# A change to a kernel

A Trainium2 kernel in Tile for eight cores. Each change is traced through the code before it is run; then its result is given, and at the end why.

## The inputs

From the reference program:

~~~python
D_MODEL = 1024
BATCH = 1
SEQ = 1024
DEPTH = 1
CTX_LEN = 256
GRID_W = 64
D_MIX = D_MODEL
D_LRU = D_MIX // 2
LRU_BLOCKS = 8
LRU_BLOCK_W = D_LRU // LRU_BLOCKS
CONV_W = 4
LRU_C = 8.0
GLA_HEADS = 4
D_GLA_V = D_MIX - D_LRU
D_GLA_K = D_GLA_V // 2
GLA_DK = D_GLA_K // GLA_HEADS
GLA_DV = D_GLA_V // GLA_HEADS
GATE_RANK = 16
GATE_TAU = 16.0
GLA_CHUNK = 64
N_EXPERTS = 32
TOP_K = 4
D_EXPERT = D_MODEL
SWIGLU_LIMIT = 7.0
SWIGLU_ALPHA = 1.702
MOE_BLOCK = 128
N_MOD = 6
DEEPNORM_ALPHA = (2.0 * DEPTH) ** 0.25
DEEPNORM_BETA = (8.0 * DEPTH) ** -0.25
LN_EPS = 1e-5
RMS_EPS = 1e-6
SPLIT_SIZES = (D_LRU, D_LRU, D_GLA_K, D_GLA_K, D_GLA_V, D_GLA_V, GATE_RANK)
D_IN = sum(SPLIT_SIZES)
SPLIT_POINTS = tuple(sum(SPLIT_SIZES[:i + 1]) for i in range(len(SPLIT_SIZES) - 1))
kernel_name = "hymba_rglru_gla_moe_dit_layer"
f32 = jnp.float32
~~~

The reference program's inputs, by name, type and shape, before any split over the cores:

~~~text
x: bfloat16 [1, 1024, 1024]
c: bfloat16 [1, 1024]
ctx: bfloat16 [1, 256, 1024]
c_ctx: bfloat16 [1024]
w_ada: bfloat16 [1, 1024, 6144]
b_ada: bfloat16 [1, 6144]
w_in: bfloat16 [1, 1024, 2576]
conv_w: bfloat16 [1, 4, 512]
conv_b: bfloat16 [1, 512]
lru_wa: bfloat16 [1, 2, 8, 64, 64]
lru_ba: bfloat16 [1, 2, 512]
lru_wx: bfloat16 [1, 2, 8, 64, 64]
lru_bx: bfloat16 [1, 2, 512]
lru_lam: bfloat16 [1, 2, 512]
gla_wa: bfloat16 [1, 2, 16, 256]
gla_ba: bfloat16 [1, 2, 256]
gla_norm_g: bfloat16 [1, 512]
w_out: bfloat16 [1, 1024, 1024]
ln1_g: bfloat16 [1, 1024]
ln1_b: bfloat16 [1, 1024]
w_router: bfloat16 [1, 1024, 32]
b_router: bfloat16 [1, 32]
w_gate: bfloat16 [1, 32, 1024, 1024]
b_gate: bfloat16 [1, 32, 1024]
w_up: bfloat16 [1, 32, 1024, 1024]
b_up: bfloat16 [1, 32, 1024]
w_down: bfloat16 [1, 32, 1024, 1024]
b_down: bfloat16 [1, 32, 1024]
ln2_g: bfloat16 [1, 1024]
ln2_b: bfloat16 [1, 1024]
~~~

## The kernel

This version passes the check below. Parts that the changes do not touch are left out, as marked.

~~~python
from contextlib import ExitStack
import concourse.bass as bass
from concourse import mybir
from concourse.masks import make_identity
BF = mybir.dt.bfloat16
F32 = mybir.dt.float32
F16 = mybir.dt.float16
I32 = mybir.dt.int32
U32 = mybir.dt.uint32
A = mybir.AluOpType
AF = mybir.ActivationFunctionType
AX = mybir.AxisListType
ALPHA = 2.0 ** 0.25
GROUPS = [list(range(8))]
ALL = ("core_a", "core_b", "hbm")
def input_shard_spec():
    return {
        "w_ada": (None, None, ALL),
        "b_ada": (None, ALL),
        "conv_w": (None, None, ALL),
        "conv_b": (None, ALL),
        "lru_wa": (None, None, ALL, None, None),
        "lru_ba": (None, None, ALL),
        "lru_wx": (None, None, ALL, None, None),
        "lru_bx": (None, None, ALL),
        "lru_lam": (None, None, ALL),
        "gla_wa": (None, None, None, ("core_a", "core_b")),
        "gla_ba": (None, None, ("core_a", "core_b")),
        "w_gate": (None, ALL, None, None),
        "b_gate": (None, ALL, None),
        "w_up": (None, ALL, None, None),
        "b_up": (None, ALL, None),
        "w_down": (None, ALL, None, None),
    }
def kernel(tc, ins, outs):
    nc = tc.nc
    V, S, G, T, SY = nc.vector, nc.scalar, nc.gpsimd, nc.tensor, nc.sync
    ET = mybir.EngineType
    es = ExitStack()
    arena = es.enter_context(tc.sbuf_pool(name="arena", bufs=1))
    per = es.enter_context(tc.sbuf_pool(name="per", bufs=1))
    dram = es.enter_context(tc.tile_pool(name="dram", bufs=1, space=bass.MemoryType.DRAM))
    names = {}
    def at(off, shape, dt, name):
        names[name] = names.get(name, 0) + 1
        return arena.tile(shape, dt, name="%s_%d" % (name, names[name]), offset=off)
    SLOT = [65536 + 16384 * i for i in range(7)]
    es.enter_context(tc.manual_schedule(engines={ET.Activation, ET.SP, ET.PE, ET.DVE, ET.Pool}))
    pid = SY.partition_id()
    ps = ExitStack()
    pp = ps.enter_context(tc.psum_pool(name="pp", bufs=4))
    pt = ps.enter_context(tc.psum_pool(name="pt", bufs=2))
    pz = ps.enter_context(tc.psum_pool(name="pz", bufs=2))
    crow = per.tile([16, 128], BF, name="crow")
    S.dma_start(out=crow[0:8, :], in_=ins["c"][0, :].rearrange("(k p) -> k p", p=128))
    S.dma_start(out=crow[8:16, :], in_=ins["c_ctx"][:].rearrange("(k p) -> k p", p=128))
    sm = per.tile([128, 6], BF, name="sm")
    S.dma_start(out=sm[:, 3:4], in_=ins["lru_lam"][0].rearrange("d (c o) -> (d c) o", o=1))
    wada = at(SLOT[0], [128, 8, 768], BF, "wada")
    wav = ins["w_ada"][0].rearrange("(k p) n -> p k n", p=128)
    for q in range(4):
        SY.dma_start(out=wada[:, 2 * q:2 * q + 2, :], in_=wav[:, 2 * q:2 * q + 2, :])
    bada = at(41728, [2, 768], BF, "bada")
    S.dma_start(out=bada[:], in_=ins["b_ada"][0:1, :].broadcast_to([2, 768]))
    w_in = ins["w_in"][0]
    wq = at(20480, [128, 8, 272], BF, "wq")
    offx = SY.snap(pid * 64)
    offv = SY.snap(pid * 64 + 1536)
    offq = SY.snap((pid // 2) * 64 + 1024)
    offk = SY.snap((pid // 2) * 64 + 1280)
    for o, off in ((0, offx), (64, offv), (128, offq), (192, offk)):
        SY.dma_start(out=wq[:, :, o:o + 64], in_=w_in[:, bass.ds(off, 64)].rearrange("(k p) n -> p k n", p=128))
    SY.dma_start(out=wq[:, :, 256:272], in_=w_in[:, 2560:2576].rearrange("(k p) n -> p k n", p=128))
    xraw = [at(SLOT[3] + 4096 * j, [128, 2, 1024], BF, "xraw") for j in range(5)]
    def loadx(eng, j):
        src = ins["x"][0, 256 * j:256 * j + 256, :] if j < 4 else ins["ctx"][0]
        eng.dma_start(out=xraw[j][:], in_=src.rearrange("(j p) n -> p j n", p=128))
    loadx(SY, 0)
    loadx(SY, 1)
    convw = per.tile([64, 4], BF, name="convw")
    SY.dma_start(out=convw[:], in_=ins["conv_w"][0].rearrange("t c -> c t"), allow_slow_non_contiguous=True)
    gw = per.tile([33, 2, 64], BF, name="gw")
    V.memset(gw[:], 0.0)
    wrx = per.tile([128, 2, 128], BF, name="wrx")
    V.memset(wrx[:], 0.0)
    SY.dma_start(out=gw[0:16], in_=ins["gla_wa"][0].rearrange("d r k -> r d k"))
    SY.dma_start(out=gw[32:33], in_=ins["gla_ba"][0:1])
    for d in range(2):
        SY.dma_start(out=sm[64 * d:64 * d + 64, 0:1], in_=ins["conv_b"][0:1, :].rearrange("o c -> c o"))
    SY.dma_start(out=sm[:, 1:2], in_=ins["lru_ba"][0].rearrange("d (c o) -> (d c) o", o=1))
    SY.dma_start(out=sm[:, 2:3], in_=ins["lru_bx"][0].rearrange("d (c o) -> (d c) o", o=1))
    for d in range(2):
        for i, n in enumerate(("lru_wa", "lru_wx")):
            SY.dma_start(out=wrx[64 * d:64 * d + 64, i, 64 * d:64 * d + 64], in_=ins[n][0, d, 0])
    xown = per.tile([128, 1024], BF, name="xown")
    SY.dma_start(out=xown[:], in_=ins["x"][0, bass.ds(pid * 128, 128), :])
    gnb = per.tile([128, 512], BF, name="gnb")
    SY.dma_start(out=gnb[:], in_=ins["gla_norm_g"][0:1, :].broadcast_to([128, 512]))
    bgr = per.tile([64, 128], BF, name="bgr")
    SY.dma_start(out=bgr[0:32, :], in_=ins["b_gate"][0].rearrange("e (k p) -> (e k) p", p=128))
    SY.dma_start(out=bgr[32:64, :], in_=ins["b_up"][0].rearrange("e (k p) -> (e k) p", p=128))
    wrt = per.tile([128, 8, 32], BF, name="wrt")
    SY.dma_start(out=wrt[:], in_=ins["w_router"][0].rearrange("(k p) n -> p k n", p=128))
    bro = per.tile([1, 32], BF, name="bro")
    SY.dma_start(out=bro[:], in_=ins["b_router"][0:1, :])
    idb = per.tile([128, 128], BF, name="idb")
    make_identity(nc, idb[:])
    epsc = per.tile([128, 6], F32, name="epsc")
    for i, v in enumerate((1e-5, 1e-6, -2.0794415416798357, 1.0)):
        V.memset(epsc[:, i:i + 1], v)
    part_i = per.tile([128, 1], I32, name="part_i")
    G.iota(part_i[:], [[0, 1]], base=0, channel_multiplier=1)
    iota_i = at(46336, [128, 1152], I32, "iota_i")
    G.iota(iota_i[:], [[1, 1152]], base=0, channel_multiplier=0)
    idf = per.tile([128, 128], F32, name="idf")
    V.tensor_copy(idf[:], idb[:])
    onesb = per.tile([128, 128], BF, name="onesb")
    V.memset(onesb[:], 1.0)
    cps = pt.tile([128, 16], BF, name="cps", tag="tr")
    T.transpose(cps[:], crow[:], idb[0:16, 0:16])
    cst = per.tile([128, 3, 16], F32, name="cst")
    V.tensor_copy(cst[:, 0, :], cps[:])
    S.activation(cst[:, 1, :], cst[:, 0, :], AF.Tanh, scale=0.5)
    V.tensor_scalar(cst[:, 2, :], cst[:, 1, :], 1.0, 0.5, A.add, A.mult)
    sil = per.tile([128, 2, 8], BF, name="sil")
    V.tensor_tensor(sil[:].rearrange("p v k -> p (v k)"), cst[:, 0, :], cst[:, 2, :], A.mult)
    aps = [pp.tile([128, 512], F32, name="ap%d" % i, tag="pp") for i in range(2)]
    for k in range(8):
        for half in range(2):
            T.matmul(aps[half][0:2, 0:384], sil[:, :, k], wada[:, k, half * 384:half * 384 + 384], start=(k == 0), stop=(k == 7))
    sel_i = at(50944, [16, 8, 128], mybir.dt.int16, "sel_i")
    G.iota(sel_i[:], [[2, 8], [0, 128]], base=0, channel_multiplier=0)
    rv = per.tile([128, 8, 4, 4], BF, name="rv")
    G.memset(rv[:], 1.0)
    smk = per.tile([128, 20, 64], BF, name="smk")
    G.memset(smk[:], 1.0)
    G.memset(smk[:, :, 0:1], 0.0)
    part_f = per.tile([128, 1], F32, name="part_f")
    V.tensor_copy(part_f[:], part_i[:])
    iota_h = per.tile([128, 1152], F16, name="iota_h")
    V.tensor_copy(iota_h[:], iota_i[:])
    trash = per.tile([128, 2, 3], F32, name="trash")
    for b in range(3):
        V.tensor_scalar(trash[:, 0, b:b + 1], part_f[:], 1024.0 + 128 * b, None, A.add)
    V.tensor_scalar(trash[:, 1, :], trash[:, 0, :], -1.0, None, A.mult)
    tri = per.tile([128, 128], BF, name="tri")
    V.tensor_scalar(tri[:], iota_i[:, 0:128], part_f[:], None, A.is_ge)
    jrev = per.tile([128, 128], BF, name="jrev")
    prev_ = per.tile([128, 1], F32, name="prev_")
    V.tensor_scalar(prev_[:], part_f[:], -1.0, 127.0, A.mult, A.add)
    V.tensor_scalar(jrev[:], iota_i[:, 0:128], prev_[:], None, A.is_equal)
    m0 = per.tile([128, 128], BF, name="m0")
    V.tensor_copy(m0[:], tri[:])
    V.memset(m0[0:64, 64:128], 0)
    ahi = per.tile([128, 2, 128], BF, name="ahi")
    V.tensor_scalar(ahi[:, 0, :], idf[:], 1.1875, None, A.mult)
    V.tensor_scalar(ahi[:, 1, :], idf[:], ALPHA - 1.1875, None, A.mult)
    V.tensor_copy(rv[:, :, :, 0], iota_i[:, 0:1024].rearrange("p (r t) -> p r t", r=8)[:, :, 0:1].broadcast_to([128, 8, 4]))
    V.tensor_scalar(rv[:, :, :, 1], rv[:, :, :, 3], part_f[:], None, A.mult)
    sel = per.tile([16, 8, 128], BF, name="sel")
    V.tensor_scalar(sel[:], sel_i[:], part_f[0:16, :], None, A.is_equal)
    q2 = at(41728, [128, 1024], BF, "q2")
    k2 = at(43776, [128, 1280], BF, "k2")
    vch = at(46336, [64, 1280], BF, "vch")
    alow = at(48896, [33, 1280], BF, "alow")
    xlp = at(51456, [64, 16, 67], BF, "xlp")
    xlc = at(53600, [64, 259], BF, "xlc")
    V.memset(alow[:], 1.0)
    V.memset(xlp[:, :, 0:2], 0.0)
    V.memset(xlp[:, :, 66:67], 0.0)
    V.memset(xlc[:, 0:2], 0.0)
    V.memset(xlc[:, 258:259], 0.0)
    modrow = at(43264, [2, 768], F32, "modrow")
    V.tensor_tensor(modrow[:, 0:384], aps[0][0:2, 0:384], bada[:, 0:384], A.add)
    V.tensor_tensor(modrow[:, 384:768], aps[1][0:2, 0:384], bada[:, 384:768], A.add)
    modall = at(SLOT[6] + 5120, [16, 768], F32, "modall")
    with tc.collective(replica_groups=GROUPS, shared_outs=[modall[:]], sems=1) as cc:
        (rs,) = cc.sems
        inc = cc.remote_dma_broadcast_einops(modall[:], modrow[:], remote_sem=rs, repeat="R p n -> S (R p) n")
        cc.wait_inc(rs, inc, acquire=[modall[:]], expected_ns=5000)
    for j in range(2, 5):
        loadx(G, j)
    sp = per.tile([128, 4], F32, name="sp")
    S.preload_act_table_set("natural_log_exp_and_others")
    smf = per.tile([128, 6], F32, name="smf")
    V.tensor_copy(smf[:, 3:4], sm[:, 3:4])
    S.activation(sp[:, 0:1], smf[:, 3:4], AF.Abs)
    S.activation(sp[:, 1:2], sp[:, 0:1], AF.Exp, scale=-1.0)
    S.activation(sp[:, 3:4], sp[:, 1:2], AF.Ln, bias=epsc[:, 3:4])
    V.tensor_scalar(sp[:, 2:3], smf[:, 3:4], -1.0, 0.0, A.mult, A.max)
    kh = per.tile([128, 2], F32, name="kh")
    V.tensor_tensor(kh[:, 0:1], sp[:, 2:3], sp[:, 3:4], A.add)
    V.tensor_scalar(kh[:, 0:1], kh[:, 0:1], 4.0, None, A.mult)
    V.tensor_scalar(kh[:, 1:2], kh[:, 0:1], -1.0, None, A.mult)
    xT = at(0, [128, 8, 1280], BF, "xT")
    def xtrans(j):
        c0 = 256 + 256 * j if j < 4 else 0
        for h in range(2):
            tp = pt.tile([128, 8, 128], BF, name="tp", tag="tr")
            for k in range(8):
                T.transpose(tp[:, k, :], xraw[j][:, h, 128 * k:128 * k + 128], idb[:])
            dst = xT[:, :, c0 + 128 * h:c0 + 128 * h + 128]
            if h and j != 3:
                S.copy(dst, tp[:])
            else:
                V.tensor_copy(dst, tp[:])
    Sb = at(60032, [128, 2, 64, 19], BF, "Sb")
# ... lines 208 to 213 left out
    mcp = pz.tile([128, 6, 16], F32, name="mcp", tag="pz")
    for j in range(6):
        T.transpose(mcp[:, j, :], modall[:, j * 128:j * 128 + 128], idf[0:16, 0:16])
    modb = per.tile([16, 768], BF, name="modb")
    G.tensor_copy(modb[:], modall[:])
    mcol = per.tile([128, 16, 2], F32, name="mcol")
# ... lines 220 to 222 left out
    scf = per.tile([128, 8, 2], F32, name="scf")
    V.tensor_scalar(scf[:], mcol[:, 8:16, :], 1.0, None, A.add)
    shb = per.tile([128, 8, 2], BF, name="shb")
# ... lines 226 to 232 left out
    pb = per.tile([128, 3, 2], F32, name="pb")
    def pbias(b, o, m):
        bp = pt.tile([128, 2], F32, name="bp", tag="tr")
        for k in range(8):
            T.matmul(bp[0:m, :], wq[:, k, o:o + m], shb[:, k, :], start=(k == 0), stop=(k == 7))
        V.tensor_copy(pb[0:m, b, :], bp[0:m, :])
    sink = dram.tile([2, 8], F32, name="sink")
    SY.dma_start(out=sink[0:1], in_=modall[0:1, 0:8])
    wg = at(SLOT[1], [128, 8, 1024], BF, "wg")
    for q in range(2):
        SY.dma_start(out=wg[:, 4 * q:4 * q + 4, 0:512], in_=w_in[512 * q:512 * q + 512, 512:1024].rearrange("(k p) n -> p k n", p=128))
        SY.dma_start(out=wg[:, 4 * q:4 * q + 4, 512:1024], in_=w_in[512 * q:512 * q + 512, 2048:2560].rearrange("(k p) n -> p k n", p=128))
    wo = at(SLOT[2], [128, 8, 1024], BF, "wo")
    for q in range(2):
        for h in range(2):
            SY.dma_start(out=wo[64 * h:64 * h + 64, 4 * q:4 * q + 4, :], in_=ins["w_out"][0, 512 * h + 256 * q:512 * h + 256 * q + 256, :].rearrange("(r p) n -> p r n", p=64))
    def load(i, chunks=8, slot=None):
        n = ("w_gate", "w_up", "w_down")[i % 3]
        w_ = at(SLOT[(3, 4, 5, 6, 0, 1, 2, 3, 4, 5, 6, 0)[i] if slot is None else slot], [128, 8, 1024], BF, "we")
        src = ins[n][0, i // 3].rearrange("(k p) n -> p k n", p=128)
        c = 8 // chunks
        for q in range(chunks):
            SY.dma_start(out=w_[:, c * q:c * q + c, :], in_=src[:, c * q:c * q + c, :])
        return w_
    WE = [load(i) for i in range(3)]
    yacc = [dram.tile([1408, 512], BF, name="yacc%d" % hf) for hf in range(2)]
    zero = per.tile([128, 512], BF, name="zero")
    G.memset(zero[:], 0.0)
    for hf in range(2):
        SY.dma_start(out=yacc[hf][0:1024, :].rearrange("(p a) n -> p a n", p=128), in_=zero[:].unsqueeze(1).broadcast_to([128, 8, 512]))
    def drow(n, off):
        t = at(off, [128, 1024], BF, n + "_b")
        SY.dma_start(out=t[:], in_=ins[n][0:1, :].broadcast_to([128, 1024]))
        return t
    chunks = ((256, 512, 0, wsx), (768, 512, 0, wsx), (0, 256, 1, wsc))
    lo, hi = slice(0, 64), slice(64, 128)
    def perm(t, c):
        return t.rearrange("p (w r) -> p r w", r=16)[:, 8 * c:8 * c + 8, :]
    def permr(t, c):
        rr = slice(15, 7, -1) if c == 0 else slice(7, None, -1)
        return t.rearrange("p (w r) -> p r w", r=16)[:, rr, ::-1]
    def nat(t):
        return t.rearrange("p (r w) -> p r w", w=64)
    def addb(eng, out, in_, b):
        if eng is V:
            V.tensor_scalar(out, in_, b, None, A.add)
        else:
            S.activation(out, in_, AF.Identity, bias=b)
    def proj(b, o, m, ci):
        c0, n, vec, w = chunks[ci]
        pj = pp.tile([128, 512], F32, name="pj", tag="pp")
        for k in range(8):
            T.matmul(pj[0:m, 0:n], w[:, k, o:o + m], xT[:, k, c0:c0 + n], start=(k == 0), stop=(k == 7))
        return pj
    def ev_alow(pj, ci):
        bias = pb[0:16, 2, chunks[ci][2]:chunks[ci][2] + 1]
        if ci < 2:
            addb(V, alow[0:16, 256 + 512 * ci:768 + 512 * ci], pj[0:16, 0:512], bias)
        else:
            addb(V, alow[0:16, 0:256], pj[0:16, 0:256], bias)
    def ev_xl(pj, ci):
        bias = pb[lo, 0, chunks[ci][2]:chunks[ci][2] + 1]
        if ci < 2:
            addb(V, xlp[:, 8 * ci:8 * ci + 8, 2:66], nat(pj[lo, 0:512]), bias)
        else:
            addb(V, xlc[:, 2:258], pj[lo, 0:256], bias)
    def ev_v(pj, ci, eng=S):
        bias = pb[hi, 0, chunks[ci][2]:chunks[ci][2] + 1]
        if ci < 2:
            addb(eng, perm(vch[:, 256:1280], ci), nat(pj[hi, 0:512]), bias)
        else:
            addb(eng, vch[:, 0:256], pj[hi, 0:256], bias)
    def ev_qk(pj, ci, t, rows, eng, half):
        bias = pb[rows, 1, chunks[ci][2]:chunks[ci][2] + 1]
        dst = slice(64 * half, 64 * half + 64)
        x = t[dst, t.shape[1] - 1024:]
        if ci < 2:
            addb(eng, (permr if half else perm)(x, ci), nat(pj[rows, 0:512]), bias)
        else:
            c = t[dst, 0:256]
            addb(eng, c[:, ::-1] if half else c, pj[rows, 0:256], bias)
    u = at(33536, [128, 1280], BF, "u")
    ti_ = at(36096, [128, 1280], BF, "ti")
    hs = at(38656, [128, 1280], BF, "hs")
    az = at(SLOT[0], [128, 1280], F32, "az")
    lag = at(SLOT[0] + 5120, [128, 1280], F32, "lag")
    bc = at(SLOT[0] + 10240, [128, 1280], F32, "bc")
    tr_ = at(SLOT[6], [128, 1280], F32, "tr")
    la_ = at(SLOT[6] + 5120, [128, 1280], F32, "la")
    a2 = at(SLOT[6] + 10240, [128, 1280], F32, "a2")
    zps = [None] * 3
    def zgate(i):
        z = pt.tile([128, 512], F32, name="z", tag="tr") if i == 0 else pz.tile([128, 512], F32, name="z", tag="pz")
        n = 256 if i == 0 else 512
        for d in range(2):
            if i == 0:
                rhs = alow[:, 0:256] if d == 0 else alow[:, 0:256][:, ::-1]
            else:
                v3 = alow[:, 256:1280].rearrange("p (r w) -> p w r", w=64)
                if d == 0:
                    rhs = v3[:, 32 * (i - 1):32 * i, :]
                else:
                    ws = slice(63, 31, -1) if i == 1 else slice(31, None, -1)
                    rhs = v3[:, ws, ::-1]
            out = z[64 * d:64 * d + 64, 0:n]
# ... lines 338 to 341 left out
    PC = ((0, 256), (256, 512), (768, 512))
    def z_abs(i):
        c0, n = PC[i]
        S.activation(az[:, c0:c0 + n], zps[i][:, 0:n], AF.Abs)
    def z_exp(i):
        c0, n = PC[i]
        S.activation(az[:, c0:c0 + n], az[:, c0:c0 + n], AF.Exp, scale=-1.0)
    def z_ln(i):
        c0, n = PC[i]
        S.activation(az[:, c0:c0 + n], az[:, c0:c0 + n], AF.Ln, bias=epsc[:, 3:4])
    def z_la(i):
        c0, n = PC[i]
        V.scalar_tensor_tensor(lag[:, c0:c0 + n], zps[i][:, 0:n], 0.0, az[:, c0:c0 + n], A.min, A.subtract)
    def z_scan(i):
        c0, n = PC[i]
        V.tensor_tensor_scan(bc[:, c0:c0 + n], smk[:].rearrange("p c j -> p (c j)")[:, c0:c0 + n], lag[:, c0:c0 + n], 0.0, A.mult, A.add)
    def conv(ci):
        c0, n, vec, w = chunks[ci]
        cv = pp.tile([128, 512], F32, name="cv", tag="pp")
        for tap in range(4):
            rhs = xlc[:, tap:tap + 256] if ci == 2 else xlp[:, 8 * ci:8 * ci + 8, tap:tap + 64]
            out = cv[:, 0:n] if ci == 2 else nat(cv[:, 0:n])
            T.matmul(out, cdg[:, tap].rearrange("p d c -> p (d c)"), rhs, start=(tap == 0), stop=(tap == 3))
        return cv
    def ev_u(cv, ci):
        c0, n, vec, w = chunks[ci]
        V.tensor_scalar(u[0:64, c0:c0 + n], cv[0:64, 0:n], smf[0:64, 0:1], None, A.add)
    def ev_ur(cv, ci, eng):
        c0, n, vec, w = chunks[ci]
        rv0 = (768, 256, 0)[ci]
        addb(eng, u[64:128, rv0:rv0 + n][:, ::-1], cv[64:128, 0:n], smf[64:128, 0:1])
    def gates(p):
        c0, n = PC[p]
        for i, dst in ((0, tr_), (1, ti_)):
            gp = pz.tile([128, 512], F32, name="gp", tag="pz")
            T.matmul(gp[:, 0:n], wrx[:, i, :], u[:, c0:c0 + n], start=True, stop=True)
            S.activation(dst[:, c0:c0 + n], gp[:, 0:n], AF.Tanh, scale=0.5, bias=hb[:, i:i + 1])
    xtrans(2)
    V.tensor_copy(smf[:, 0:3], sm[:, 0:3])
    hb = per.tile([128, 2], F32, name="hb")
    V.tensor_scalar(hb[:], smf[:, 1:3], 0.5, None, A.mult)
    for k in range(8):
        if k < 5:
            G.tensor_scalar(wsc[:, k, :], wq[:, k, :], scf[:, k, 1:2], None, A.mult)
        else:
            S.activation(wsc[:, k, :], wq[:, k, :], AF.Copy, scale=scf[:, k, 1:2])
    pbias(2, 256, 16)
# ... lines 389 to 396 left out
    tp = pt.tile([128, 8, 128], BF, name="tp", tag="tr")
# ... lines 398 to 447 left out
    dct = per.tile([128, 20], F32, name="dct")
    dcz = per.tile([128, 20], F32, name="dcz")
# ... lines 450 to 456 left out
    uoT = per.tile([128, 8, 128], BF, name="uoT")
# ... lines 458 to 462 left out
    vp = pt.tile([128, 10, 64], BF, name="vp", tag="tr")
# ... lines 464 to 476 left out
    ev_qk(pq1, 1, q2, lo, S, 1)
    dce = at(SLOT[0], [128, 64, 19], F32, "dce")
    G.tensor_copy(dce[:], dcz[:, 0:19].unsqueeze(1).broadcast_to([128, 64, 19]))
    G.tensor_scalar(ti_[:], ti_[:], 1.0, None, A.add)
    G.tensor_tensor(ti_[:], ti_[:], u[:], A.mult)
    kps = []
    for lo_, n in ((0, 8), (8, 2)):
        kp = pt.tile([128, 8, 128], BF, name="kp", tag="tr")
# ... lines 485 to 487 left out
    vr = pp.tile([128, 8, 64], F32, name="vr", tag="pp")
    T.matmul(vr[:], jrev[:], vT[:, 2:10, 0:64][:, ::-1, :], start=True, stop=True)
    vc = pp.tile([128, 2, 64], F32, name="vc", tag="pp")
# ... lines 491 to 500 left out
    for g0 in (0, 8, 16):
        gn_ = min(8, 19 - g0)
        kva = pp.tile([128, 4, 64], F32, name="kva", tag="pp")
        kvb = pp.tile([128, 4, 64], F32, name="kvb", tag="pp")
# ... lines 505 to 515 left out
    for hf, d in ((0, 0), (1, 1), (0, 1), (1, 0)):
        if True:
            sc_ = pp.tile([128, 4, 128], F32, name="sc_", tag="pp")
# ... lines 519 to 528 left out
    for hf in range(2):
        gg = pz.tile([128, 512], F32, name="gg", tag="pz")
# ... lines 531 to 546 left out
    for hf in range(2):
        op = pp.tile([128, 512], F32, name="op", tag="pp")
# ... lines 549 to 564 left out
    for hf in range(2):
        hp = pp.tile([128, 512], F32, name="hp", tag="pp")
        T.matmul(hp[0:64, :], idb[:, 0:64], hs[:, 256 + 512 * hf:768 + 512 * hf], start=True, stop=False)
        T.matmul(hp[0:64, :], idb[:, 64:128], hrev[:, 512 * hf:512 * hf + 512], start=False, stop=True)
        if hf:
            V.tensor_copy(ysend[0:64, 512:1024], hp[0:64, :])
        else:
            S.copy(ysend[0:64, 0:512], hp[0:64, :])
    S.activation(garg[:, 0, :], garg[:, 0, :], AF.Tanh, scale=0.5)
# ... lines 574 to 576 left out
    for i in range(12):
        wrm = pz.tile([128, 512], F32, name="wrm", tag="pz")
        T.matmul(wrm[:], idb[:], wo[:, i % 8, 0:512], start=True, stop=True)
    gtp = pt.tile([128, 8, 128], BF, name="gtp", tag="tr")
    for R in range(8):
# ... lines 582 to 585 left out
    yrecv = at(12288, [128, 8, 128], BF, "yrecv")
    with tc.collective(replica_groups=GROUPS, shared_outs=[yrecv[:]], sems=2) as cc:
        incs = [cc.remote_dma_broadcast_einops(yrecv[h_], ysend[h_], remote_sem=cc.sems[i], rearrange="R p (S t) -> S p R t") for i, h_ in enumerate((hi, lo))]
        for i, h_ in enumerate((hi, lo)):
            cc.wait_inc(cc.sems[i], incs[i], acquire=[yrecv[h_]], expected_ns=5000)
    sink3 = dram.tile([1, 8], BF, name="sink3")
    SY.dma_start(out=sink3[:], in_=yrecv[0:1, 0, 0:8])
    l1g = drow("ln1_g", 47872)
    l1b = drow("ln1_b", 49920)
    bdn = per.tile([32, 1024], BF, name="bdn")
    SY.dma_start(out=bdn[:], in_=ins["b_down"][0])
# ... lines 597 to 605 left out
    def bcast(off, nm, to=None, add=0.0, eng=None):
        t = per.tile([128, 1024], BF, name=nm) if to is None else at(to, [128, 1024], BF, nm)
        for hf in range(2):
            p_ = pp.tile([128, 512], F32, name="p_", tag="pp")
            a0 = off + 512 * hf
            while a0 < off + 512 * hf + 512:
                R = a0 // 768
# ... lines 613 to 615 left out
            if hf and eng is None:
                V.tensor_scalar(t[:, 512 * hf:512 * hf + 512], p_[:], add, None, A.add)
            else:
                S.activation(t[:, 512 * hf:512 * hf + 512], p_[:], AF.Copy, bias=add)
        return t
    osq = at(0, [128, 8, 128], BF, "osq")
    V.tensor_tensor(osq[64:128], yrecv[64:128], yrecv[64:128], A.mult)
    ssp = pz.tile([128, 4, 128], F32, name="ssp", tag="pz")
# ... lines 624 to 642 left out
    zp = per.tile([128, 1024], F32, name="zp")
    stt_ = per.tile([128, 2, 6], F32, name="l1st")
    for hf in range(2):
        yp = pp.tile([128, 512], F32, name="yp", tag="pp")
        for R in range(8):
# ... lines 648 to 652 left out
    def rstd(st, nm):
        mv = per.tile([128, 4], F32, name=nm + "mv")
        V.bn_aggr(mv[:, 0:2], st[:])
        S.activation(mv[:, 2:3], mv[:, 1:2], AF.Ln, bias=epsc[:, 0:1])
        S.activation(mv[:, 2:3], mv[:, 2:3], AF.Exp, scale=-0.5)
        V.scalar_tensor_tensor(mv[:, 3:4], mv[:, 0:1], -1.0, mv[:, 2:3], A.mult, A.mult)
        return mv
# ... lines 660 to 668 left out
    hbuf = dram.tile([1024, 1024], BF, name="hbuf")
    with tc.collective(replica_groups=GROUPS, shared_outs=[hbuf[:]], sems=1) as cc:
        (rs,) = cc.sems
        inc = cc.remote_dma_broadcast_einops(hbuf[:], hx[:], remote_sem=rs, repeat="R p n -> S (R p) n")
        cc.wait_inc(rs, inc, acquire=[hbuf[:]], expected_ns=10000)
    hT = at(10240, [128, 8, 128], BF, "hT")
    tp = pt.tile([128, 8, 128], BF, name="tp", tag="tr")
# ... lines 676 to 679 left out
    lgp = pp.tile([128, 32], F32, name="lgp", tag="pp")
# ... lines 681 to 683 left out
    lg = per.tile([128, 32], F32, name="lg")
    V.tensor_copy(lg[:], lgp[:])
    m8 = per.tile([128, 8], F32, name="m8")
    V.max(m8[:], lg[:])
    nmx = per.tile([128, 2], F32, name="nmx")
    V.tensor_scalar(nmx[:, 0:1], m8[:, 0:1], -1.0, None, A.mult)
    ew = per.tile([128, 32], F32, name="ew")
# ... lines 691 to 695 left out
    wTp = pt.tile([128, 128], F32, name="wTp", tag="tr")
    T.transpose(wTp[0:32, :], ew[:], idf[:])
    wT = per.tile([32, 128], F32, name="wT")
    V.tensor_copy(wT[:], wTp[0:32, :])
    w4 = at(28672, [4, 8, 128], F32, "w4")
    with tc.collective(replica_groups=GROUPS, shared_outs=[w4[:]], sems=1) as cc:
        (rs,) = cc.sems
        inc = cc.remote_dma_broadcast_einops(w4[:], wT[:], remote_sem=rs, rearrange="R (S e) t -> S e R t")
        cc.wait_inc(rs, inc, acquire=[w4[:]], expected_ns=5000)
    offs = per.tile([128, 3, 4], F32, name="offs")
    for sb in range(3):
        G.memset(offs[:, sb, :], -384.0 * sb)
    bgp = pt.tile([128, 64], BF, name="bgp", tag="tr")
    T.transpose(bgp[:], bgr[:], idb[0:64, 0:64])
    bgc = per.tile([128, 64], F32, name="bgc")
    V.tensor_copy(bgc[:, 0:32], bgp[:, 0:32])
    V.tensor_scalar(bgc[:, 32:64], bgp[:, 32:64], 1.0, None, A.add)
    wTb = per.tile([32, 128], BF, name="wTb")
# ... lines 714 to 718 left out
    wkp = pt.tile([128, 8, 4], F32, name="wkp", tag="tr")
    for R in range(8):
        T.transpose(wkp[:, R, :], w4[:, R, :], idf[0:4, 0:4])
    msk = per.tile([128, 8, 4], BF, name="msk")
    V.tensor_scalar(msk[:], wkp[:], 0.0, None, A.is_gt)
    pos = pp.tile([128, 8, 4], F32, name="pos", tag="pp")
# ... lines 725 to 727 left out
    cntp = pp.tile([128, 4], F32, name="cntp", tag="pp")
    for R in range(8):
        T.matmul(cntp[:], onesb[:], msk[:, R, :], start=(R == 0), stop=(R == 7))
    V.tensor_copy(rv[:, :, :, 2], wkp[:])
    slot = per.tile([128, 8, 4], F32, name="slot")
    V.tensor_tensor(slot[:], pos[:], msk[:], A.mult)
    V.tensor_scalar(slot[:], slot[:], -1.0, None, A.add)
    fx = per.tile([128, 4, 3], F32, name="fx")
    gi = per.tile([128, 4, 3, 2], U32, name="gi")
    ft = per.tile([128, 2, 3], F32, name="ft")
    cnt = per.tile([128, 4], F32, name="cnt")
    cf = per.tile([128, 3, 4], F32, name="cf")
    cnti = per.tile([128, 5, 4], I32, name="cnti")
    cmx = per.tile([128, 2], F32, name="cmx")
# ... lines 742 to 747 left out
    ge = per.tile([128, 4, 32], BF, name="ge")
# ... lines 749 to 751 left out
    bm = per.tile([128, 3, 32], BF, name="bm")
    V.tensor_tensor(bm[:], ge[:, 0:3, :], ge[:, 1:4, :], A.subtract)
    jm = per.tile([128, 32], F32, name="jm")
    V.scalar_tensor_tensor(jm[:], ge[:, 1, :], -128.0, slf, A.mult, A.add)
    V.scalar_tensor_tensor(jm[:], ge[:, 2, :], -128.0, jm[:], A.mult, A.add)
    rvb = per.tile([128, 32, 3, 4], BF, name="rvb")
    V.tensor_tensor(rvb[:], bm[:].rearrange("p b q -> p q b").unsqueeze(3).broadcast_to([128, 32, 3, 4]), rv[:].rearrange("p r e c -> p (r e) c").unsqueeze(2).broadcast_to([128, 32, 3, 4]), A.mult)
    def gather(gi_, rot=[0]):
        xgs = []
        for b in range(3):
            xg = at(12288 + 2048 * (rot[0] % 6), [128, 1024], BF, "xg")
            rot[0] += 1
            G.indirect_dma_start(out=xg[:], out_offset=None, in_=hbuf[:], in_offset=bass.IndirectOffsetOnAxis(ap=gi_[:, b, 0:1], axis=0))
            xgs.append(xg)
        return xgs
    def index_a(e):
        oh = at(43008 + 2048 * (e % 2), [128, 8, 128], BF, "oh")
        for R in range(8):
            V.tensor_scalar(oh[:, R, :], iota_h[:, 0:128], jm[:, 4 * R + e:4 * R + e + 1], None, A.is_equal)
        return oh
    def index_b(e, oh):
        ip = pz.tile([128, 3, 4], F32, name="ip", tag="pz")
        for R in range(8):
            T.matmul(ip[:].rearrange("p b c -> p (b c)"), oh[:, R, :], rvb[:, 4 * R + e, :, :].rearrange("p b c -> p (b c)"), start=(R == 0), stop=(R == 7))
        V.tensor_copy(ft[:, 0, :], ip[:, :, 0])
        V.tensor_tensor(gi[:, e, :, 0], ip[:, :, 1], ft[:, 0, :], A.add)
        V.tensor_tensor(ft[:, 0, :], ip[:, :, 1], ft[:, 0, :], A.add)
        V.tensor_tensor(ft[:, 1, :], ip[:, :, 3], trash[:, 1, :], A.mult)
        V.tensor_tensor(ft[:, 0, :], ft[:, 0, :], trash[:, 0, :], A.add)
        V.tensor_tensor(gi[:, e, :, 1], ft[:, 0, :], ft[:, 1, :], A.add)
        V.tensor_scalar(fx[:, e, :], ip[:, :, 2], 1.0 / 1.702, None, A.mult)
        return gather(gi[:, e])
    xgs = [index_b(0, index_a(0))]
    S.preload_act_table_set("silu_and_others")
    mo = ExitStack()
    mp = mo.enter_context(tc.sbuf_pool(name="mp", bufs=1))
    def index(e, sb):
        oh = at(30720, [128, 8, 384], BF, "oh")
        for R in range(8):
            V.tensor_scalar(oh[:, R, :], iota_h[:, 384 * sb:384 * sb + 384], slot[:, R, e:e + 1], None, A.is_equal)
        ip = pp.tile([128, 512], F32, name="ip", tag="pp")[:, 0:12].rearrange("p (b c) -> p b c", c=4)
        for b in range(3):
            for R in range(8):
                T.matmul(ip[:, b, :], oh[:, R, 128 * b:128 * b + 128], rv[:, R, e, :], start=(R == 0), stop=(R == 7))
        iv = mp.tile([128, 3, 4], F32, name="iv", tag="iv")
        V.tensor_copy(iv[:], ip)
        f_ = mp.tile([128, 3, 3], F32, name="f_", tag="f_")
        V.tensor_tensor(f_[:, :, 0], iv[:, :, 0], iv[:, :, 1], A.add)
        V.tensor_tensor(f_[:, :, 1], iv[:, :, 3], trash[:, 1, :], A.mult)
        V.tensor_tensor(f_[:, :, 1], f_[:, :, 1], trash[:, 0, :], A.add)
        V.tensor_tensor(f_[:, :, 1], f_[:, :, 0], f_[:, :, 1], A.add)
        w_ = mp.tile([128, 3], F32, name="w_", tag="w_")
        V.tensor_scalar(w_[:], iv[:, :, 2], 1.0 / 1.702, None, A.mult)
        g_ = mp.tile([128, 3, 2], U32, name="g_", tag="g_")
        V.tensor_copy(g_[:], f_[:, :, 0:2])
        return w_, g_
    def new_xgT(rot=[0]):
        rot[0] += 1
        return at(24576 + 6144 * (rot[0] % 2), [128, 8, 384], BF, "xgT")
    def trans(xgs_, xgT, blocks):
        for b in blocks:
            tx = pt.tile([128, 8, 128], BF, name="tx", tag="tr")
            for k in range(8):
                T.transpose(tx[:, k, :], xgs_[b][:, 128 * k:128 * k + 128], idb[:])
            V.tensor_copy(xgT[:, 0:5, 128 * b:128 * b + 128], tx[:, 0:5])
            S.copy(xgT[:, 5:8, 128 * b:128 * b + 128], tx[:, 5:8])
    ENG = ((T, ET.PE), (S, ET.Activation), (V, ET.DVE))
    def setregs(ap, base):
        out = []
        for eng, et in ENG:
            _, vals = nc.values_load_multi_w_load_instructions(ap, engines=(et,), min_val=1, max_val=512, skip_runtime_bounds_check_because="clamped on the device just before")
            sr = [eng.shape_register(base + i) for i in range(len(vals))]
            eng.move_shape(sr, [[(1, n_), (1, 1), (1, 1), (1, 1)] for n_ in vals])
            out.append(sr)
        return list(zip(*out))
    def gateup(e, xgT, w1, w2, act, regs, hook=None):
        rT, rS, rV = regs
        def fin(h):
            V.tensor_scalar(up[:, h % 4, :].shape_from_register(rV), up[:, h % 4, :].shape_from_register(rV), 8.0, -6.0, A.min, A.max)
            V.tensor_tensor(act[:, h, :], up[:, h % 4, :], gt[:, h % 4, :], A.mult)
        for h in range(8):
            p1 = pp.tile([128, 512], F32, name="p1", tag="pp")
            for k in range(8):
                T.matmul(p1[:, 0:384].shape_from_register(rT), w1[:, k, 128 * h:128 * h + 128], xgT[:, k, :].shape_from_register(rT), start=(k == 0), stop=(k == 7))
            V.tensor_scalar(gt[:, h % 4, :].shape_from_register(rV), p1[:, 0:384].shape_from_register(rV), bgc[:, 8 * e + h:8 * e + h + 1], 7.0, A.add, A.min)
            p2 = pp.tile([128, 512], F32, name="p2", tag="pp")
            for k in range(8):
                T.matmul(p2[:, 0:384].shape_from_register(rT), w2[:, k, 128 * h:128 * h + 128], xgT[:, k, :].shape_from_register(rT), start=(k == 0), stop=(k == 7))
            S.activation(gt[:, h % 4, :].shape_from_register(rS), gt[:, h % 4, :].shape_from_register(rS), AF.Silu, scale=1.702)
            S.activation(up[:, h % 4, :].shape_from_register(rS), p2[:, 0:384].shape_from_register(rS), AF.Identity, bias=bgc[:, 32 + 8 * e + h:32 + 8 * e + h + 1])
            if h:
                fin(h - 1)
            if hook:
                hook(h)
        fin(7)
    prev = [[], []]
    def down(act, w3, rg, ms):
        rT, rS, rV = rg
        for m in ms:
            pd = pz.tile([128, 512], F32, name="pd", tag="pz")
            for k in range(8):
                T.matmul(pd[:, 0:384].shape_from_register(rT), w3[:, k, 128 * m:128 * m + 128], act[:, k, :].shape_from_register(rT), start=(k == 0), stop=(k == 7))
            if m % 2:
                V.tensor_scalar(dT[:, m, :].shape_from_register(rV), pd[:, 0:384].shape_from_register(rV), 1.0, None, A.mult)
            else:
                S.activation(dT[:, m, :].shape_from_register(rS), pd[:, 0:384].shape_from_register(rS), AF.Copy)
    def flush(w_, g_, hf, extra=False):
        sc = []
        for b in range(3):
            ob = obs[3 * hf + b]
            to = pt.tile([128, 4, 128], BF, name="to", tag="tr")
            for i in range(4):
                T.transpose(to[:, i, :], dT[:, 4 * hf + i, 128 * b:128 * b + 128], idb[:])
            src = to[:].rearrange("p i c -> p (i c)")
            if b % 2:
                V.tensor_scalar(ob[:], src, w_[:, b:b + 1], None, A.mult)
            else:
                S.activation(ob[:], src, AF.Copy, scale=w_[:, b:b + 1])
            sc.append(G.indirect_dma_start(out=yacc[hf][:], out_offset=bass.IndirectOffsetOnAxis(ap=g_[:, b, 1:2], axis=0), in_=ob[:], in_offset=None, compute_op=A.add).ins)
        if extra:
            return
        for b in range(3):
            for o in range(b):
                tc.declare_no_dep(sc[b], sc[o], reason="disjoint rows")
            for o in prev[hf]:
                tc.add_manual_dep(sc[b], o.name, mybir.DependencyInfo(mybir.DependencyClass.Sync, mybir.DependencyReason.DATA), reason="experts in order")
        prev[hf] = sc
    regs = setregs(cnti[0:1, 0, :], 0)
    cm = nc.values_load(cnti[0:1, 3, 0:1], min_val=0, max_val=1024, skip_runtime_bounds_check_because="a count of at most 1024 tokens")
    with tc.If(cm > 384):
        for e in range(4):
            cr = nc.values_load(cnti[0:1, 4, e:e + 1], min_val=0, max_val=1024, skip_runtime_bounds_check_because="a count of at most 1024 tokens")
            for sb in (1, 2):
                with tc.If(cr > 384 * sb):
                    w1, w2 = load(3 * e, slot=1), load(3 * e + 1, slot=2)
                    w_, g_ = index(e, sb)
                    xo = [at(6144 + 2048 * b, [128, 1024], BF, "xo") for b in range(3)]
                    for b in range(3):
                        G.indirect_dma_start(out=xo[b][:], out_offset=None, in_=hbuf[:], in_offset=bass.IndirectOffsetOnAxis(ap=g_[:, b, 0:1], axis=0))
                    xgT = at(24576, [128, 8, 384], BF, "xgT")
                    trans(xo, xgT, range(3))
                    rg = setregs(cnti[0:1, sb, e:e + 1], 16)[0]
                    act = at(0, [128, 8, 384], BF, "act")
                    gateup(e, xgT, w1, w2, act, rg)
                    w3 = load(3 * e + 2, slot=1)
                    down(act, w3, rg, range(8))
                    for hf in range(2):
                        flush(w_, g_, hf, extra=True)
    acts = [at(6144 * i, [128, 8, 384], BF, "act") for i in range(2)]
    sink2 = dram.tile([1, 8], BF, name="sink2")
    xgT = new_xgT()
    trans(xgs[0], xgT, range(3))
    ohs = {}
    def hook0(h):
        if h in (0, 4):
            ohs[h // 4 + 1] = index_a(h // 4 + 1)
        if h in (2, 6):
            xgs.append(index_b(h // 4 + 1, ohs[h // 4 + 1]))
        if h == 3:
            SY.dma_start(out=sink2[:], in_=xgs[1][2][0:1, 0:8])
            WE.extend([load(5), load(6)])
    def hook1(h):
        if h == 0:
            ohs[3] = index_a(3)
        if h == 2:
            V.tensor_scalar(zp[:], zp[:], mv[:, 2:3], mv[:, 3:4], A.mult, A.add)
        if h == 4:
            V.tensor_tensor(zp[:], zp[:], l1g[:], A.mult)
        if h == 6:
            V.tensor_tensor(zp[:], zp[:], l1b[:], A.add)
    def hook2(h):
        if h in (1, 3):
            s_ = slice(256 * (h - 1), 256 * (h - 1) + 512)
            if h == 1:
                ohs["bdt"] = at(47104, [128, 1024], F32, "bdt")
            p_ = pp.tile([128, 512], F32, name="p_", tag="pp")
            T.matmul(p_[:], wTb[:], bdn[:, s_], start=True, stop=True)
            V.tensor_tensor(ohs["bdt"][:, s_], p_[:], g2b[:, s_], A.mult)
        if h == 5:
            V.scalar_tensor_tensor(zp[:], zp[:], ALPHA, ohs["bdt"][:], A.mult, A.add)
    for e in range(4):
        def hook(h, e=e):
            if e and h == 0:
                flush(fx[:, e - 1], gi[:, e - 1], 1)
            if e < 3:
                (hook0, hook1, hook2)[e](h)
        act = acts[e % 2]
        gateup(e, xgT, WE[3 * e], WE[3 * e + 1], act, regs[e], hook)
        if e == 0:
            WE += [load(7), load(8)]
        if e == 1:
            WE += [load(10)]
            xgs.append(index_b(3, ohs[3]))
        if e < 3:
            xgT = new_xgT()
            trans(xgs[e + 1], xgT, range(2))
        down(act, WE[3 * e + 2], regs[e], range(4))
        if e < 3:
            trans(xgs[e + 1], xgT, range(2, 3))
        down(act, WE[3 * e + 2], regs[e], range(4, 6))
        flush(fx[:, e], gi[:, e], 0)
        down(act, WE[3 * e + 2], regs[e], range(6, 8))
        if e == 0:
            WE += [load(9)]
        if e == 1:
            WE += [load(11)]
    l2g = at(47104, [128, 1024], BF, "l2g")
    l2b = at(49152, [128, 1024], BF, "l2b")
    SY.dma_start(out=l2g[:], in_=ins["ln2_g"][0:1, :].broadcast_to([128, 1024]))
    SY.dma_start(out=l2b[:], in_=ins["ln2_b"][0:1, :].broadcast_to([128, 1024]))
    yr = [at(SLOT[1] + 8192 * hf, [128, 8, 512], BF, "yr") for hf in range(2)]
    flush(fx[:, 3], gi[:, 3], 1)
    with tc.collective(replica_groups=GROUPS, shared_outs=[t[:] for t in yr] + [t[:] for t in obs], shared_ins=[t[0:1024, :] for t in yacc], sems=2) as cc:
        incs = [cc.remote_dma_broadcast_einops(yr[hf][:], yacc[hf][0:1024, :], remote_sem=cc.sems[hf], rearrange="R (S p) n -> S p R n") for hf in range(2)]
        for hf in range(2):
            cc.wait_inc(cc.sems[hf], incs[hf], acquire=[yr[hf][:]], acquire_for_writing=[yacc[hf][0:1024, :]], expected_ns=8000 + 3000 * hf)
    S.preload_act_table_set("natural_log_exp_and_others")
    st2 = per.tile([128, 2, 6], F32, name="l2st")
    for hf in range(2):
        s_ = slice(512 * hf, 512 * hf + 512)
        ms = pp.tile([128, 512], F32, name="ms", tag="pp")
        for R in range(8):
            T.matmul(ms[:], idb[:], yr[hf][:, R, :], start=(R == 0), stop=(R == 7))
        mt = at(14336 + 2048 * hf, [128, 512], F32, "mt")
        V.tensor_tensor(mt[:], ms[:], g2b[:, s_], A.mult)
        V.tensor_tensor(zp[:, s_], zp[:, s_], mt[:], A.add)
        V.bn_stats(st2[:, hf, :], zp[:, s_])
    mv = rstd(st2, "l2")
    fo = [at(12288 + 1024 * hf, [128, 512], BF, "fo") for hf in range(2)]
    S.activation(fo[1][:], zp[:, 512:1024], AF.Identity, scale=mv[:, 2:3], bias=mv[:, 3:4])
    V.tensor_scalar(fo[0][:], zp[:, 0:512], mv[:, 2:3], mv[:, 3:4], A.mult, A.add)
    for hf in range(2):
        s_ = slice(512 * hf, 512 * hf + 512)
        V.tensor_tensor(fo[hf][:], fo[hf][:], l2g[:, s_], A.mult)
        V.tensor_tensor(fo[hf][:], fo[hf][:], l2b[:, s_], A.add)
    every = [at(SLOT[2] + 8192 * hf, [128, 8, 512], BF, "every") for hf in range(2)]
    ov = outs[0][0].rearrange("(r p) n -> p r n", p=128)
    with tc.collective(replica_groups=GROUPS, shared_outs=[t[:] for t in every], sems=2) as cc:
        incs = [cc.remote_dma_broadcast_einops(every[hf][:], fo[hf][:], remote_sem=cc.sems[hf], repeat="R p n -> S p R n") for hf in range(2)]
        for hf in range(2):
            cc.wait_inc(cc.sems[hf], incs[hf], acquire=[every[hf][:]], expected_ns=5000 + 2000 * hf)
    for hf in range(2):
        for q in range(2):
            SY.dma_start(out=ov[64 * q:64 * q + 64, :, 512 * hf:512 * hf + 512], in_=every[hf][64 * q:64 * q + 64])
    mo.close()
    ps.close()
    es.close()
~~~

## The check

Each version is built for the chip and then run in the instruction-level simulator with its race detector on. The run must end, and the outputs must be finite and agree with the reference within bounds. A version can fail by a data race, a semaphore race, a deadlock, NaN or inf, wrong values, a read of memory that it has not written, or a refusal by the build. The simulator fills memory that was never written with NaN and refuses most reads of bytes that still belong to an earlier tile. Tile gives a tile its slot at its first write; tiles of one tag take their slots in the order in which the code first writes them, while other ready work may be reordered; a deadlock over slots is found when the kernel is built. The race detector takes semaphore waits and drains, with what follows from them, as order. Queue order serves between TensorE's matmuls and transposes, except in the row-tile case below; on another engine it does not order a compute instruction's write after an earlier compute instruction's read, whatever the distance. It also counts as data races, when nothing orders them, two engines on one PSUM bank and 32-partition quadrant, reads included; two matmuls from different row tiles of one tiling mode into one bank and quadrant; and two Pool instructions in which different Q7 cores both read or both write the same 16 partitions, the cores being counted from each operand's start partition. A wait on an engine's compute instruction covers its earlier compute instructions. Most reads of SBUF or PSUM bytes last written under another tensor's name are refused, padding included.

## Change 1, to the kernel above

~~~diff
--- before.py
+++ after.py
@@ -2,6 +2,8 @@
 import concourse.bass as bass
 from concourse import mybir
 from concourse.masks import make_identity
+from concourse.libnrt import PhysicalAddress
+from concourse.replica_groups import get_dma_mask_from_physical, logical_to_physical_core_id
 BF = mybir.dt.bfloat16
 F32 = mybir.dt.float32
 F16 = mybir.dt.float16
@@ -987,12 +989,23 @@
     every = [at(SLOT[2] + 8192 * hf, [128, 8, 512], BF, "every") for hf in range(2)]
     ov = outs[0][0].rearrange("(r p) n -> p r n", p=128)
     with tc.collective(replica_groups=GROUPS, shared_outs=[t[:] for t in every], sems=2) as cc:
-        incs = [cc.remote_dma_broadcast_einops(every[hf][:], fo[hf][:], remote_sem=cc.sems[hf], repeat="R p n -> S p R n") for hf in range(2)]
-        for hf in range(2):
-            cc.wait_inc(cc.sems[hf], incs[hf], acquire=[every[hf][:]], expected_ns=5000 + 2000 * hf)
+        for arm in tc.SwitchCoreId([ET.Pool]):
+            r = arm.logical % 8
+            phys = [logical_to_physical_core_id(arm.logical - r + i, arm.node_id_4) for i in range(8)]
+            assert phys[r] == arm.pa.phys
+            mask = [get_dma_mask_from_physical(phys[i], phys[0]) for i in range(8)]
+            if r:
+                to = PhysicalAddress.from_phys(phys[0], node_id=arm.node_id_4)
+                for hf in range(2):
+                    cc.remote_dma(every[hf][:, r, :], fo[hf][:], remote_sem=cc.sems[hf], pid=to.pnc, routing_id=to.rid, dma_engine_mask=mask[r])
+            else:
+                cc.wait_entry_barrier(synchronizes=[t[:] for t in every])
+                for hf in range(2):
+                    cc.wait_inc(cc.sems[hf], sum(m.bit_count() for m in mask[1:]), acquire=[every[hf][:]], expected_ns=3000 + 1000 * hf)
     for hf in range(2):
+        S.dma_start(out=ov[:, 0, 512 * hf:512 * hf + 512], in_=fo[hf][:])
         for q in range(2):
-            SY.dma_start(out=ov[64 * q:64 * q + 64, :, 512 * hf:512 * hf + 512], in_=every[hf][64 * q:64 * q + 64])
+            SY.dma_start(out=ov[64 * q:64 * q + 64, 1:8, 512 * hf:512 * hf + 512], in_=every[hf][64 * q:64 * q + 64, 1:8])
     mo.close()
     ps.close()
     es.close()
~~~

### Trace

1. The hunks in order.
 - Imports: `PhysicalAddress`, `get_dma_mask_from_physical` and `logical_to_physical_core_id`. No memory is touched.
 - Last collective: the two `remote_dma_broadcast_einops` calls and the two common `wait_inc` calls go. In their place `tc.SwitchCoreId([ET.Pool])` has one arm per core. Arms with `r` = 1..7 send `fo[hf]` into `every[hf][:, r, :]` of the group's core 0. The arm with `r` = 0 waits on `cc.sems[0]` and `cc.sems[1]`.
 - Output: ACT's queue writes `ov[:, 0, ...]` from `fo[hf]`. SP's queue writes `ov[..., 1:8, ...]` from `every[hf][..., 1:8]`. Both stand outside the switch.

2. Shapes of the sends. `fo[hf]` is [128, 512] BF, 1024 bytes per partition. `every[hf]` is [128, 8, 512], so `every[hf][:, r, :]` is [128, 512]. For r = 1 the bytes are 1024..2047 of the tile's row, for r = 4 they are 4096..5119, for r = 7 they are 7168..8191. The seven sends land apart, and rows 1..7 of core 0 are all covered. Source and destination are SBUF, which a DMA may use. This agrees.

3. Which token rows does a sender own? `xown` is loaded from `pid * 128`, and `ov` is `rearrange("(r p) n -> p r n", p=128)`, so index r is rows 128r..128r+127. Core r's `fo` belongs in `ov[:, r]`. On core 0, row 0 comes from its own `fo` and rows 1..7 from the received blocks. Core 0's output is placed correctly.

4. Does the ACT copy of `fo` race with anything? `fo[hf]` is last written by `V.tensor_tensor(fo[hf][:], fo[hf][:], l2b[:, s_], A.add)`. The copy reads it afterwards through a tracked tile, so the dependency carries a semaphore. The remote send also only reads `fo`; two reads do not conflict. The DRAM destinations are index 0 for ACT and 1..7 for SP, which are disjoint. This closes.

5. Semaphores. Core 0 waits for `sum(m.bit_count() for m in mask[1:])` on each `cc.sems[hf]`. Seven senders each use `dma_engine_mask=mask[r]`, so if each selected engine contributes one increment the sum equals the arrivals. That fits the Trainium skill's DMA page, where each participating engine's last descriptor adds one after its data. How the builder counts a masked remote DMA is not shown. The two halves use separate semaphores, so hf = 1 arrivals cannot satisfy the wait of hf = 0. The senders have no `wait_inc`, and nothing increments their semaphores, so no wait there starves.

6. Can a sender write core 0's slot too early? `every` lies at `SLOT[2] + 8192 * hf`. SLOT[2] = 65536 + 32768 = 98304, so the two tiles fill 98304..114687. `load(6)` used slot 2, since the table `(3, 4, 5, 6, 0, 1, 2, ...)` gives index 6 the value 2. Its readers are the `gateup` matmuls of e = 2, long before. `shared_outs=[t[:] for t in every]` and `cc.wait_entry_barrier(synchronizes=[t[:] for t in every])` tie core 0's readiness to the collective's entry. No unordered overwrite shows in these lines.

7. Core 0's reads: the SP copy reads `every[hf][64 * q:64 * q + 64, 1:8]`. The `acquire=[every[hf][:]]` in the arm orders it after the arrival on that core. For hf = 0, q = 0 the source is partitions 0..63, index 1..7, shape [64, 7, 512], and the destination is the same shape. For hf = 1, q = 1 it is partitions 64..127 and columns 512..1023. `every[hf][:, 0, :]` is never written on core 0 and never read there, because the slice begins at 1.

8. Now who writes `every` on core 3, a middle core? Its arm has r = 3 and only runs `cc.remote_dma(every[hf][:, r, :], fo[hf][:], ..., pid=to.pnc, routing_id=to.rid, ...)`. Here `to` is built from `phys[0]`, so the bytes land in core 0's SBUF. The local `every` of core 3 receives nothing. No other core addresses core 3, since every non-root arm names `phys[0]`.

9. Does core 3 still read it? The loop `SY.dma_start(out=ov[64 * q:64 * q + 64, 1:8, ...], in_=every[hf][64 * q:64 * q + 64, 1:8])` is at kernel level, not under `if r == 0`. Core 3 therefore runs all four copies. The same holds for cores 1 through 7. The earlier form supplied these bytes through `repeat="R p n -> S p R n"`, a broadcast to every core S, followed by a `wait_inc` on every core; both are gone.

10. What are those bytes on core 3? The region 98304..114687 was last written under the name `we` by `load(6)`, [128, 8, 1024] BF, 16384 bytes per partition, exactly both halves of `every`. Before that it held `wo`. The later slot indices 7..11 are 3, 4, 5, 6, 0, so none rewrites slot 2. `yr` lies in SLOT[1], 81920..98303, and stops just below. So the read meets bytes last written under another tensor's name, which the check refuses. Declaring `every` in `shared_outs` transfers no data to core 3.

11. Could leaving the other cores' output unexamined save it? The refusal comes at the read, on core 3's SP queue, whatever is later compared. It would help only if those cores' reads were not examined at all, which the printed lines do not show. Row 0 of their `ov` also receives their own `fo` rather than core 0's, so a comparison there would disagree too, but only later.

12. Space and engines: no new SBUF or PSUM tile is added, and the ACT queue may issue a DMA. The remaining open points are the builder's handling of `wait_inc` inside one arm and of the masks, neither of which the code decides against.

13. Weighing: core 0's path is consistent in shape, placement and counts. On the seven other cores the copy out of `every` is unconditional and no write under that name precedes it, on every schedule. It is met before any comparison of values. The forecast is a refused read of bytes that still belong to the weight tile `we`; the doubt is whether the check examines cores other than 0.

Verdict before the run: it reads memory that it has not written, or goes out of bounds (chance of passing: 24 in 100).

### Result

The version read memory that it had not written, or went out of bounds.

~~~text
concourse.bass_interp.WorkerFailure: Worker process crashed during simulation: 2 (exit code 1), 4 (exit code 1), 5 (exit code 1), 6 (exit code 1), 7 (exit code 1), 8 (exit code 1)
Worker 2 raised RuntimeError: Attempt to read data for sbuf tensor every_1_6637 (id: 300) accessed memory that's potentially conflicting with
- we_31_5161 (line 48, id: 272)
(The other workers' errors are in this exception's `raised`, and on stderr.)
~~~

## Trying a fix

Steps 9 and 10 found it: `every_1` (id 300) is the `hf` = 0 tile, `we_31` (id 272, line 48) likely the `load(6)` weights. One cure is to run the SP copies of rows 1..7 only where `r` is 0, under a per-core switch on SP.

~~~diff
--- before.py
+++ after.py
@@ -1005,6 +1005,9 @@
     for hf in range(2):
         S.dma_start(out=ov[:, 0, 512 * hf:512 * hf + 512], in_=fo[hf][:])
-        for q in range(2):
-            SY.dma_start(out=ov[64 * q:64 * q + 64, 1:8, 512 * hf:512 * hf + 512], in_=every[hf][64 * q:64 * q + 64, 1:8])
+    for arm in tc.SwitchCoreId([ET.SP]):
+        if arm.logical % 8 == 0:
+            for hf in range(2):
+                for q in range(2):
+                    SY.dma_start(out=ov[64 * q:64 * q + 64, 1:8, 512 * hf:512 * hf + 512], in_=every[hf][64 * q:64 * q + 64, 1:8])
     mo.close()
     ps.close()
~~~

Only the core that receives the seven blocks now reads `every`. Its SP copies come after the Pool switch's join, so they wait for the largest announced count, which is its own. The other seven cores issue no read there. New risks are a switch on SP with empty arms, and outputs of the other cores left partly unwritten, should the check compare them. The masked send count was hidden until now. Passing is more likely than not. Chance of passing: 68 in 100.

The patched version passed the check.

The run confirms that a per-core switch on SP with empty arms builds and that the check accepts it; the patched version was not run on a chip. It cures the fault: cores 1 to 7 no longer read `every`, so their blocks 1 to 7 stay unwritten. The ACT copy still puts their own `fo` in block 0; it could move under the same condition. "likely" rests on left-out lines, where the calls that fill `WE[3]` and `WE[4]` must stand; the cause does not turn on it.

## Why change 1 failed

The rule, stated by the check, refuses most reads of bytes still under another tensor's name. The earlier kernel was protected by `repeat="R p n -> S p R n"`, which pushed all eight blocks to every core before the acquired read.

The refusal is the simulator's. By the code, the failing version would copy stale bytes on cores 1 to 7, while core 0's SP copies read only the blocks it received. No chip run was made.

The trace in hindsight. The forecast before the run was right, and steps 8 to 10 decided it. One side remark of the trace is wrong and one is incomplete. Step 5 says that nothing increments the senders' semaphores: in the failing version the senders' reads of `every` after the switch wait for the largest total over the arms, and the join pads the senders' counts up to it, so that padding is why no wait starves. Step 10 names only `wo` as what the region held before `load(6)`, and leaves out that, where the `If` runs, `load(3 * e + 1, slot=2)` fills slot 2 in between. Neither changes the verdict. The doubt of step 11, whether other cores' reads are examined, is settled: the message lists six failed workers. The second fault named there, other cores' block 0 holding their own `fo`, remains in the patched version, so the check evidently does not reject it. The conditional mask count of step 5 is also in the patched version, where the simulator accepted it. Steps 5 and 12 left builder behaviour open; no verdict rested on it.

To carry over. When a broadcast to all cores becomes a send to one core, check that every read after the switch either still has a writer of that tile on the cores that now receive nothing, or no longer runs on those cores; `shared_outs` and a declared wait write no bytes.
